# A change to a kernel

A Trainium2 kernel in Tile. Each change is traced through the code before it is run; then its result is given, and at the end why.

## The inputs

From the reference program:

~~~python
D_MODEL = 2048
BATCH = 1
SEQ = 256
DEPTH = 1
MIX_WIDTH = D_MODEL
CHUNK = 128
SGU_HEADS = 8
SGU_WIDTH = MIX_WIDTH // 2
SGU_HEAD_DIM = SGU_WIDTH // SGU_HEADS
RET_HEADS = 8
RET_WIDTH = MIX_WIDTH - SGU_WIDTH
RET_HEAD_DIM = RET_WIDTH // RET_HEADS
IN_WIDTH = 2 * SGU_WIDTH + 4 * RET_WIDTH
D_FF = ((8 * D_MODEL // 3 + 255) // 256) * 256
ROPE_BASE = 10000.0
EPS = 1e-6
kernel_name = "hybrid_sgu_retention_block"
_first_inputs = setup_inputs
_narrow_inputs = setup_inputs
_drawn_inputs = setup_inputs
def setup_inputs(seed: int = 0) -> dict:
    key = jax.random.key(seed)
    ks = jax.random.split(key, 18)
    f = jnp.float32
    n = lambda k, shape, s: jax.random.normal(k, shape, f) * s
    return {
        "x": jax.random.normal(ks[0], (BATCH, SEQ, D_MODEL), f),
        "norm1_g": 1.0 + n(ks[1], (DEPTH, D_MODEL), 0.02),
        "w_in": n(ks[2], (DEPTH, D_MODEL, IN_WIDTH), D_MODEL ** -0.5),
        "sgu_ln_g": 1.0 + n(ks[3], (DEPTH, SGU_HEADS, SGU_HEAD_DIM), 0.02),
        "sgu_ln_b": n(ks[4], (DEPTH, SGU_HEADS, SGU_HEAD_DIM), 0.02),
        "w_spatial": n(ks[5], (DEPTH, SGU_HEADS, CHUNK, CHUNK), CHUNK ** -0.5),
        "b_spatial": 1.0 + n(ks[6], (DEPTH, SGU_HEADS, CHUNK), 0.02),
        "ret_gn_g": 1.0 + n(ks[7], (DEPTH, RET_HEADS, RET_HEAD_DIM), 0.02),
        "ret_gn_b": n(ks[8], (DEPTH, RET_HEADS, RET_HEAD_DIM), 0.02),
        "w_out": n(ks[9], (DEPTH, MIX_WIDTH, D_MODEL), MIX_WIDTH ** -0.5),
        "norm2_g": 1.0 + n(ks[10], (DEPTH, D_MODEL), 0.02),
        "w_gate": n(ks[11], (DEPTH, D_MODEL, D_FF), D_MODEL ** -0.5),
        "w_up": n(ks[12], (DEPTH, D_MODEL, D_FF), D_MODEL ** -0.5),
        "w_down": n(ks[13], (DEPTH, D_FF, D_MODEL), D_FF ** -0.5),
        "final_norm_g": 1.0 + n(ks[14], (D_MODEL,), 0.02),
    }
def setup_inputs(seed=0):
    import zlib
    import numpy as np
    out = dict(_first_inputs(seed))
    spreads = {}
    factors = {'sgu_ln_g': 7.903,
     'sgu_ln_b': 7.821,
     'b_spatial': 5.05,
     'ret_gn_g': 8.0,
     'ret_gn_b': 8.0,
     'norm2_g': 5.061,
     'final_norm_g': 2.783}
    for name, (base, spread) in spreads.items():
        noise = np.random.default_rng([zlib.crc32(name.encode()), seed]).standard_normal(out[name].shape)
        drawn = base * np.exp(spread * noise) if base else spread * noise
        out[name] = __import__('jax').numpy.asarray(drawn.astype(out[name].dtype))
    for name, factor in factors.items():
        out[name] = (out[name] * factor).astype(out[name].dtype)
    return out
def setup_inputs(seed=0):
    out = dict(_narrow_inputs(seed))
    wider = {'sgu_ln_g': 4.13,
     'sgu_ln_b': 4.11,
     'b_spatial': 3.97,
     'ret_gn_g': 4.27,
     'ret_gn_b': 4.52,
     'final_norm_g': 3.13}
    for name, times in wider.items():
        mean = out[name].mean()
        out[name] = (mean + times * (out[name] - mean)).astype(out[name].dtype)
    return out
def setup_inputs(seed=0):
    import zlib
    import numpy as np
    out = dict(_drawn_inputs(seed))
    spreads = {}
    factors = {}
    for name, (base, spread) in spreads.items():
        noise = np.random.default_rng([zlib.crc32(name.encode()), seed]).standard_normal(out[name].shape)
        drawn = base * np.exp(spread * noise) if base else spread * noise
        out[name] = __import__('jax').numpy.asarray(drawn.astype(out[name].dtype))
    for name, factor in factors.items():
        out[name] = (out[name] * factor).astype(out[name].dtype)
    return out
~~~

## The kernel

This version passes the check below.

~~~python
import itertools
from contextlib import ExitStack
import concourse.bass as bass
import concourse.tile as tile
from concourse import mybir
from concourse._compat import with_exitstack
F32 = mybir.dt.float32
F32R = mybir.dt.float32r
I32 = mybir.dt.int32
AF = mybir.ActivationFunctionType
ALU = mybir.AluOpType
PSUM = bass.MemoryType.PSUM
P = 128
S = 256
NT = S // P
D = 2048
KD = D // P
H = 8
SGU = 1024
DFF = 5632
KF = DFF // P
NC = 512
HC = NC // P
NF = DFF // NC
EPS = 1e-6
PAD_BIG = 480
PAD_BASE = 40
SEVEN_GU = (1, 3, 5)
WARM = 10
@with_exitstack
def block_kernel(ctx: ExitStack, tc: tile.TileContext, a: dict, out: bass.AP):
    nc = tc.nc
    big = ctx.enter_context(tc.tile_pool(name="big", bufs=1))
    wp = ctx.enter_context(tc.tile_pool(name="wp", bufs=3))
    base = ctx.enter_context(tc.tile_pool(name="base", bufs=1))
    acc = ctx.enter_context(tc.tile_pool(name="acc", bufs=4, space=PSUM))
    sm = ctx.enter_context(tc.tile_pool(name="sm", bufs=4, space=PSUM))
    def mm(o, l, r, start, stop):
        nc.tensor.matmul(o, lhsT=l, rhs=r, start=start, stop=stop)
    def split(src, cols, step):
        parts = []
        for c in range(0, cols, step):
            hi = wp.tile([P, step], F32R, name="hi", bufs=4, padded_shape=[P, 1024])
            lo = wp.tile([P, step], F32R, name="lo", bufs=4, padded_shape=[P, 1024])
            nc.scalar.copy(hi, src[:, c:c + step])
            nc.vector.tensor_tensor(out=lo, in0=src[:, c:c + step], in1=hi.bitcast(F32), op=ALU.subtract)
            parts.append((hi, lo))
        return parts
    def load_piece(src, step=1024):
        raw = wp.tile([P, 2048], F32, name="raw", bufs=3)
        nc.sync.dma_start(raw, src)
        return split(raw, 2048, step)
    def rsqrt(v, n, pool):
        t = pool.tile([P, n], I32, name="rs_t", bufs=2, padded_shape=[P, 8])
        y = pool.tile([P, n], I32, name="rs_y", bufs=2, padded_shape=[P, 8])
        w = pool.tile([P, n], F32, name="rs_w", bufs=2, padded_shape=[P, 8])
        nc.vector.tensor_single_scalar(t, v.bitcast(I32), 1, op=ALU.logical_shift_right)
        nc.vector.tensor_scalar(out=y, in0=t, scalar1=-1.0, scalar2=float(0x5F3759DF), op0=ALU.mult, op1=ALU.add)
        yf = y.bitcast(F32)
        for i in range(3):
            r = pool.tile([P, n], F32, name="rs_r", bufs=6, padded_shape=[P, 8])
            nc.vector.tensor_tensor(out=w, in0=yf, in1=yf, op=ALU.mult)
            nc.vector.scalar_tensor_tensor(out=w, in0=w, scalar=-0.5, in1=v, op0=ALU.mult, op1=ALU.mult)
            nc.vector.scalar_tensor_tensor(out=r, in0=w, scalar=1.5, in1=yf, op0=ALU.add, op1=ALU.mult)
            yf = r
        return yf
    def row_rstd(parts, pool):
        n = parts.shape[1]
        v = pool.tile([P, 1], F32, name="rs_v", bufs=2)
        nc.vector.tensor_reduce(out=v, in_=parts[:, 0:n - 1], op=ALU.add, axis=mybir.AxisListType.X)
        nc.vector.tensor_scalar(out=v, in0=v, scalar1=1.0 / D, scalar2=EPS, op0=ALU.mult, op1=ALU.add)
        w = pool.tile([P, 1], F32, name="rs_u", bufs=2)
        nc.vector.tensor_scalar(
            out=w, in0=parts[:, n - 1:n], scalar1=1.0 / D, scalar2=v, op0=ALU.mult, op1=ALU.add)
        return rsqrt(w, 1, pool)
    big.tile([P, PAD_BIG], F32, name="pad_big")
    base.tile([P, PAD_BASE], F32, name="pad_base")
    x_sb = [big.tile([P, D], F32, name=f"x{n}") for n in range(NT)]
    hT = [big.tile([P, 4, 2 * S], F32R, name=f"hT{i}") for i in range(4)]
    mT = [big.tile([P, 4, 2 * S], F32R, name=f"mT{i}") for i in range(4)]
    head = base.tile([P, 2 * KD + 2 * S], F32, name="head")
    cols = head[:, 0:2 * KD]
    ident = base.tile([P, P], F32, name="ident")
    ones = base.tile([P, P], F32, name="ones")
    sq1 = base.tile([P, NT, 4], F32, name="sq1")
    sq2 = base.tile([P, NT, 4], F32, name="sq2")
    sq3 = base.tile([P, NT, 4], F32, name="sq3")
    def gemm_tok(lT, pieces, order, todo=(), apart=0):
        ps = [acc.tile([P, NC], F32, name="acc") for _ in range(NT)]
        todo = dict(todo)
        k_first, k_last = 4 * order[0], 4 * order[-1] + 3
        def row_tile(n, ks):
            for k, wh, wl in ks:
                ah = lT[k // 4][:, k % 4, n * P:(n + 1) * P]
                al = lT[k // 4][:, k % 4, S + n * P:S + (n + 1) * P]
                mm(ps[n], ah, wh, k == k_first, False)
                mm(ps[n], ah, wl, False, False)
                mm(ps[n], al, wh, False, k == k_last)
        kept = []
        for i, g in enumerate(order):
            for f in todo.get(i, ()):
                f()
            parts = pieces(g)
            per = 4 // len(parts)
            ks = [
                (4 * g + per * j + q, hi[:, q * NC:(q + 1) * NC], lo[:, q * NC:(q + 1) * NC])
                for j, (hi, lo) in enumerate(parts) for q in range(per)
            ]
            if i < len(order) - apart:
                for k in ks:
                    for n in range(NT):
                        row_tile(n, [k])
            else:
                kept += ks
        if kept:
            for n in range(NT):
                row_tile(n, kept)
        return ps
    p1 = ExitStack()
    mix = p1.enter_context(tc.tile_pool(name="mix", bufs=1))
    nc.vector.memset(ones, 1.0)
    for _ in range(WARM):
        ps = sm.tile([P, NC], F32, name="sm")
        mm(ps[:, 0:P], ones, ones, True, True)
    warm = mix.tile([P, 1], F32, name="warm")
    nc.scalar.activation(warm, ones[:, 0:1], AF.Silu)
    def work():
        return mix.tile([P, NC], F32, name="work", bufs=22)
    def const8():
        return mix.tile([P, H, P], F32, name="const8", bufs=2)
    first = []
    for g in range(4):
        raw = wp.tile([P, 2048], F32, name="raw", bufs=3)
        xt = [work() for _ in range(2)]
        for j in range(2):
            if g == 0 and j == 0:
                nc.sync.dma_start(head, a["head"])
                xt[0] = head[:, 2 * KD:2 * KD + 2 * S]
            else:
                nc.sync.dma_start(xt[j], a["xT"][2 * g + j])
            if g == 0:
                for c in range(2 * j, 2 * j + 2):
                    nc.sync.dma_start(raw[:, c * NC:(c + 1) * NC], a["w_in"][0, g][:, c * NC:(c + 1) * NC])
        if g > 0:
            nc.sync.dma_start(raw, a["w_in"][0, g])
        if g == 0:
            first += split(raw[:, 0:NC], NC, NC)
        for q in range(4):
            k = 4 * g + q
            src = xt[q // 2][:, q % 2 * S:(q % 2 + 1) * S]
            nc.scalar.activation(hT[g][:, q, 0:S], src, AF.Copy, scale=cols[:, k:k + 1])
            nc.vector.scalar_tensor_tensor(
                out=hT[g][:, q, S:2 * S], in0=src, scalar=cols[:, k:k + 1],
                in1=hT[g][:, q, 0:S].bitcast(F32), op0=ALU.mult, op1=ALU.subtract)
            if g == 0 and q < 3:
                first += split(raw[:, (q + 1) * NC:(q + 2) * NC], NC, NC)
        if g > 0:
            first.append(split(raw, 2048, NC if g == 1 else 1024))
    first = [first[0:4]] + first[4:]
    csn = mix.tile([P, NT, 2, 64], F32, name="csn")
    wsT, xi = const8(), const8()
    tril = mix.tile([P, P], F32, name="tril")
    vecs = mix.tile([P, 2 * H], F32, name="vecs")
    bs, zeta = vecs[:, 0:H], vecs[:, H:2 * H]
    gains = {}
    def load_x():
        for n in range(NT):
            nc.sync.dma_start(x_sb[n], a["x"][n * P:(n + 1) * P])
        nc.sync.dma_start(csn, a["csn"])
    def load_gains(i):
        gains[i] = mix.tile([P, 2, SGU], F32, name="gains")
        nc.sync.dma_start(gains[i], a["gains"][2 * i:2 * i + 2].partition_broadcast(P))
    def load_sgu():
        nc.sync.dma_start(wsT, a["wsT"])
        nc.sync.dma_start(tril, a["tril"])
        nc.sync.dma_start(vecs, a["vecs"])
        nc.gpsimd.tensor_tensor(out=wsT, in0=wsT, in1=tril.unsqueeze(1).broadcast_to([P, H, P]), op=ALU.mult)
    def load_xi():
        nc.sync.dma_start(ident, a["ident"])
        nc.sync.dma_start(xi, a["xi"].partition_broadcast(P))
    def load_decay():
        st["decay"] = const8()
        nc.sync.dma_start(st["decay"], a["decay"])
    def sumsq(src, dst):
        junk = wp.tile([P, NC], mybir.dt.bfloat16, name="junk", bufs=1)
        nc.scalar.activation(junk, src, AF.Square, accum_out=dst)
    rstd1, cosr, sinr, nsinr = [], [], [], []
    def stats1():
        for n in range(NT):
            for c in range(4):
                sumsq(x_sb[n][:, c * NC:(c + 1) * NC], sq1[:, n, c:c + 1])
            r = base.tile([P, 1], F32, name=f"rstd1_{n}")
            nc.vector.tensor_copy(r, row_rstd(sq1[:, n, :], base))
            rstd1.append(r)
            for lst, src, f in ((cosr, csn[:, n, 0, :], 1.0), (sinr, csn[:, n, 1, :], 1.0), (nsinr, csn[:, n, 1, :], -1.0)):
                t = mix.tile([P, 64], F32, name=f"rot{len(cosr)}{len(sinr)}{len(nsinr)}")
                nc.vector.tensor_scalar(out=t, in0=src, scalar1=r, scalar2=f, op0=ALU.mult, op1=ALU.mult)
                lst.append(t)
    def w_in_pieces(c):
        if c == 0:
            return lambda g: first[g]
        return lambda g: load_piece(a["w_in"][c, g])
    def heads(t):
        return t.rearrange("p (h d) -> p h d", h=HC)
    def norm_heads(src, dst, gi, half):
        st = mix.tile([P, HC, 6], F32, name="st", bufs=2)
        mv = mix.tile([P, HC, 2], F32, name="mv", bufs=2)
        v = mix.tile([P, HC], F32, name="var", bufs=2)
        for h in range(HC):
            nc.vector.bn_stats(out=st[:, h, :], in_=src[:, h * P:(h + 1) * P])
        for h in range(HC):
            nc.vector.bn_aggr(out=mv[:, h, :], in_=st[:, h, :])
        nc.vector.tensor_scalar(out=v, in0=mv[:, :, 1], scalar1=EPS, scalar2=None, op0=ALU.add)
        r = rsqrt(v, HC, mix)
        for h in range(HC):
            nc.vector.tensor_scalar(
                out=dst[:, h * P:(h + 1) * P], in0=src[:, h * P:(h + 1) * P],
                scalar1=mv[:, h, 0:1], scalar2=r[:, h:h + 1], op0=ALU.subtract, op1=ALU.mult)
        cs = slice(half * NC, (half + 1) * NC)
        nc.gpsimd.tensor_tensor(out=dst, in0=dst, in1=gains[gi][:, 0, cs], op=ALU.mult)
        nc.gpsimd.tensor_tensor(out=dst, in0=dst, in1=gains[gi][:, 1, cs], op=ALU.add)
    st = {}
    def scaled(ps, n):
        t = work()
        nc.scalar.activation(t, ps, AF.Copy, scale=rstd1[n])
        return t
    def evac_vs(half, ps):
        for n in range(NT):
            st["vs", half, n] = scaled(ps[n], n)
    def norm_vs(half):
        for n in range(NT):
            t = st["vs", half, n]
            norm_heads(t, t, 0, half)
    def evac_rot(key, half, ps):
        for n in range(NT):
            t = work()
            u = work()
            shape = [P, HC, 2, 64]
            p4, t4, u4 = (z.rearrange("p (h e d) -> p h e d", h=HC, e=2) for z in (ps[n], t, u))
            nc.vector.tensor_tensor(
                out=t4, in0=p4, in1=cosr[n].unsqueeze(1).unsqueeze(1).broadcast_to(shape), op=ALU.mult)
            half_shape = [P, HC, 64]
            nc.vector.tensor_tensor(
                out=u4[:, :, 0, :], in0=p4[:, :, 1, :], in1=nsinr[n].unsqueeze(1).broadcast_to(half_shape), op=ALU.mult)
            nc.vector.tensor_tensor(
                out=u4[:, :, 1, :], in0=p4[:, :, 0, :], in1=sinr[n].unsqueeze(1).broadcast_to(half_shape), op=ALU.mult)
            nc.gpsimd.tensor_tensor(out=t, in0=t, in1=u, op=ALU.add)
            st[key, half, n] = t
    def evac_vr(half, ps):
        for n in range(NT):
            t = scaled(ps[n], n)
            st["vr", half, n] = t
        z = work()
        nc.gpsimd.tensor_tensor(
            out=heads(z), in0=heads(st["vr", half, 0]),
            in1=zeta[:, half * HC:(half + 1) * HC].unsqueeze(2).broadcast_to([P, HC, P]), op=ALU.mult)
        st["vz", half] = z
    def evac_g(half, ps):
        for n in range(NT):
            t = work()
            nc.scalar.activation(t, ps[n], AF.Silu, scale=rstd1[n])
            nc.vector.tensor_tensor(out=t, in0=t, in1=st["on", half, n], op=ALU.mult)
            st["y", H // HC + half, n] = t
    def evac_u(half, ps):
        for n in range(NT):
            t = work()
            nc.vector.scalar_tensor_tensor(
                out=t, in0=ps[n], scalar=rstd1[n], in1=st["mb", half, n], op0=ALU.mult, op1=ALU.mult)
            st["y", half, n] = t
    def sgu(half):
        for n in range(NT):
            ps = sm.tile([P, NC], F32, name="sm")
            v = st["vs", half, n]
            for h in range(HC):
                mm(ps[:, h * P:(h + 1) * P], wsT[:, half * HC + h, :], v[:, h * P:(h + 1) * P], True, True)
            t = work()
            nc.vector.tensor_tensor(
                out=heads(t), in0=heads(ps),
                in1=bs[:, half * HC:(half + 1) * HC].unsqueeze(2).broadcast_to([P, HC, P]), op=ALU.add)
            st["mb", half, n] = t
    def turn(key, half):
        for n in range(NT):
            ps = sm.tile([P, NC], F32, name="sm")
            src = st[key, half, n]
            for h in range(HC):
                nc.tensor.transpose(ps[:, h * P:(h + 1) * P], src[:, h * P:(h + 1) * P], ident)
            t = work()
            nc.scalar.copy(t, ps)
            st[key + "T", half, n] = t
            if key == "q" and n == 1:
                t = work()
                nc.vector.tensor_tensor(
                    out=heads(t), in0=heads(ps), in1=xi[:, half * HC:(half + 1) * HC, :], op=ALU.mult)
                st["qx", half] = t
    def scores(half):
        for n in range(NT):
            ps = sm.tile([P, NC], F32, name="sm")
            q, k = st["qT", half, n], st["kT", half, n]
            for h in range(HC):
                hs = slice(h * P, (h + 1) * P)
                mm(ps[:, hs], k[:, hs], q[:, hs], True, True)
            t = work()
            nc.vector.tensor_tensor(
                out=heads(t), in0=heads(ps), in1=st["decay"][:, half * HC:(half + 1) * HC, :], op=ALU.mult)
            st["sc", half, n] = t
        ps = sm.tile([P, NC], F32, name="sm")
        for h in range(HC):
            hs = slice(h * P, (h + 1) * P)
            mm(ps[:, hs], st["k", half, 0][:, hs], st["vz", half][:, hs], True, True)
        t = work()
        nc.scalar.copy(t, ps)
        st["kv", half] = t
    def attend(half):
        for n in range(NT):
            ps = sm.tile([P, NC], F32, name="sm")
            for h in range(HC):
                hs = slice(h * P, (h + 1) * P)
                mm(ps[:, hs], st["sc", half, n][:, hs], st["vr", half, n][:, hs], True, n == 0)
                if n == 1:
                    mm(ps[:, hs], st["qx", half][:, hs], st["kv", half][:, hs], False, True)
            t = work()
            norm_heads(ps, t, 1, half)
            st["on", half, n] = t
    def turn_y(quarter):
        for n in range(NT):
            ps = sm.tile([P, NC], F32, name="sm")
            src = st["y", quarter, n]
            for h in range(HC):
                nc.tensor.transpose(ps[:, h * P:(h + 1) * P], src[:, h * P:(h + 1) * P], ident)
            hi = mT[quarter][:, :, n * P:(n + 1) * P]
            lo = mT[quarter][:, :, S + n * P:S + (n + 1) * P]
            nc.scalar.copy(hi, heads(ps))
            nc.vector.tensor_tensor(out=lo, in0=heads(ps), in1=hi.bitcast(F32), op=ALU.subtract)
    plan = [
        (lambda ps: evac_vs(0, ps), {}),
        (lambda ps: evac_vs(1, ps), {2: [load_x], 3: [stats1]}),
        (lambda ps: evac_rot("q", 0, ps), {1: [lambda: load_gains(0), lambda: norm_vs(0)], 2: [load_sgu], 3: [load_xi]}),
        (lambda ps: evac_rot("k", 0, ps), {0: [lambda: norm_vs(1)], 1: [lambda: sgu(0)], 2: [lambda: turn("q", 0)]}),
        (lambda ps: evac_vr(0, ps), {0: [lambda: sgu(1)], 1: [load_decay], 2: [lambda: turn("k", 0)], 3: [lambda: load_gains(1)]}),
        (lambda ps: evac_rot("q", 1, ps), {2: [lambda: scores(0)]}),
        (lambda ps: evac_rot("k", 1, ps), {2: [lambda: attend(0), lambda: turn("q", 1)]}),
        (lambda ps: evac_vr(1, ps), {2: [lambda: turn("k", 1)]}),
        (lambda ps: evac_g(0, ps), {2: [lambda: scores(1)]}),
        (lambda ps: evac_g(1, ps), {2: [lambda: attend(1), lambda: turn_y(2)]}),
        (lambda ps: evac_u(0, ps), {2: [lambda: turn_y(3)]}),
        (lambda ps: evac_u(1, ps), {2: [lambda: turn_y(0)]}),
    ]
    waiting = None
    for i, (evac, todo) in enumerate(plan):
        if i == 1:
            todo[3].append(waiting)
        ps = gemm_tok(hT, w_in_pieces(i), range(4), todo)
        if i == 0:
            waiting = lambda ps=ps, evac=evac: evac(ps)
        else:
            evac(ps)
    h2 = hT
    def residual1(c, n, ps, sq):
        xs = x_sb[n][:, c * NC:(c + 1) * NC]
        nc.vector.tensor_tensor(out=xs, in0=ps, in1=xs, op=ALU.add)
        sumsq(xs, sq[:, n, c:c + 1])
    def residual(c, ps, sq):
        for n in range(NT):
            residual1(c, n, ps[n], sq)
    def sums_of(x11, x12, x21, x22, dst):
        t = ff.tile([P, 4, P], F32, name="sums", bufs=1)
        nc.vector.tensor_tensor(out=t[:, 0, :], in0=x21, in1=x22, op=ALU.add)
        nc.vector.tensor_tensor(out=t[:, 1, :], in0=x21, in1=x11, op=ALU.subtract)
        nc.vector.tensor_tensor(out=t[:, 2, :], in0=t[:, 0, :], in1=x11, op=ALU.subtract)
        nc.vector.tensor_tensor(out=t[:, 3, :], in0=x12, in1=t[:, 2, :], op=ALU.subtract)
        nc.scalar.copy(dst[:, 0, :, :], t)
        nc.vector.tensor_tensor(out=dst[:, 1, :, :], in0=t, in1=dst[:, 0, :, :].bitcast(F32), op=ALU.subtract)
    def turn_x(c):
        for half in range(2):
            ps = sm.tile([P, NC], F32, name="sm")
            for j in range(2):
                k = 4 * c + 2 * half + j
                for n in range(NT):
                    nc.tensor.transpose(
                        ps[:, j * S + n * P:j * S + (n + 1) * P], x_sb[n][:, k * P:(k + 1) * P], ident)
            for j in range(2):
                k = 4 * c + 2 * half + j
                g2 = cols[:, KD + k:KD + k + 1]
                src = ps[:, j * S:(j + 1) * S]
                nc.scalar.activation(h2[c][:, 2 * half + j, 0:S], src, AF.Copy, scale=g2)
                nc.vector.scalar_tensor_tensor(
                    out=h2[c][:, 2 * half + j, S:2 * S], in0=src, scalar=g2,
                    in1=h2[c][:, 2 * half + j, 0:S].bitcast(F32), op0=ALU.mult, op1=ALU.subtract)
            p = 2 * c + half
            if p in SEVEN_GU:
                hf = ff.tile([P, 2, S], F32, name="hf", bufs=1)
                for j in range(2):
                    g2 = cols[:, KD + 2 * p + j:KD + 2 * p + j + 1]
                    nc.scalar.activation(hf[:, j, :], ps[:, j * S:(j + 1) * S], AF.Copy, scale=g2)
                sums_of(hf[:, 0, 0:P], hf[:, 1, 0:P], hf[:, 0, P:], hf[:, 1, P:], h2s[p])
    for c in range(4):
        todo = {3: [lambda: turn_y(1)]} if c == 0 else {2: [lambda: turn_x(c - 1)]}
        ps = gemm_tok(mT, lambda g: load_piece(a["w_out"][c, g]), [2, 3, 0, 1], todo)
        residual(c, ps, sq2)
        if c == 0:
            p1.close()
            ff = ctx.enter_context(tc.tile_pool(name="ff", bufs=1))
            h2s = {p: ff.tile([P, 2, 4, P], F32R, name=f"h2s{p}") for p in SEVEN_GU}
    af = [ff.tile([P, 4, S], F32, name=f"af{j}") for j in range(NF)]
    rstd2 = []
    def pair_classic(src):
        return load_piece(src)
    odd = itertools.count()
    def pair_seven(src):
        raw = wp.tile([P, 2048], F32, name="raw", bufs=3)
        nc.sync.dma_start(raw, src)
        b12, b22, b21 = raw[:, 0:NC], raw[:, 2 * NC:3 * NC], raw[:, 3 * NC:]
        t = big.tile([P, 4 * NC], F32, name=f"mT{next(odd) % 2}")
        t13, t24 = t[:, 0:2 * NC], t[:, 2 * NC:]
        (plain,) = split(raw[:, NC:3 * NC], 2 * NC, 2 * NC)
        nc.vector.tensor_tensor(
            out=t13.rearrange("p (b c) -> p b c", b=2), in0=b12.unsqueeze(1).broadcast_to([P, 2, NC]),
            in1=raw[:, NC:3 * NC].rearrange("p (b c) -> p b c", b=2), op=ALU.subtract)
        nc.vector.tensor_tensor(out=t24[:, 0:NC], in0=b22, in1=t13[:, 0:NC], op=ALU.subtract)
        nc.vector.tensor_tensor(out=t24[:, NC:], in0=b21, in1=t24[:, 0:NC], op=ALU.subtract)
        (one,) = split(t13, 2 * NC, 2 * NC)
        (last,) = split(b21, NC, NC)
        (two,) = split(t24, 2 * NC, 2 * NC)
        cut = lambda part, h: tuple(x[:, h * NC:(h + 1) * NC] for x in part)
        return {1: cut(plain, 0), 3: cut(plain, 1), 5: cut(one, 0), 7: cut(one, 1),
                6: cut(two, 0), 4: cut(two, 1), 2: cut(last, 0)}
    def three(bank, left, right, start, stop):
        (lh, ll), (rh, rl) = left, right
        mm(bank, lh, rh, start, False)
        mm(bank, lh, rl, False, False)
        mm(bank, ll, rh, False, stop)
    odd_quad = itertools.count()
    def quad(src, order, seven, left, forms, todo=(), apart=0):
        todo = dict(todo)
        bank = {k: acc.tile([P, NC], F32, name="acc") for k in ("11", "12", "21", "22")}
        begun, mixed = set(), {}
        last7 = max([i for i, p in enumerate(order) if p in seven], default=-1)
        classic_left = [p for p in order if p not in seven]
        if seven:
            for k in (1, 5, 7, 6):
                bank[k] = sm.tile([P, NC], F32, name="sm")
        where = {1: 1, 2: "11", 3: "12", 4: "21", 5: 5, 6: 6, 7: 7}
        def go(b, l, r, stop):
            three(bank[b], l, r, b not in begun, stop)
            begun.add(b)
        kept = []
        for i, p in enumerate(order):
            for f in todo.get(i, ()):
                f()
            if p in seven:
                right = pair_seven(src(p))
                for k in (1, 3, 5, 7, 2, 6, 4) if i else (1, 5, 7, 6, 3, 2, 4):
                    whole = i == len(order) - 1 if isinstance(where[k], str) else i == last7
                    go(where[k], forms(p, k), right[k], whole)
                if i == last7:
                    t = big.tile([P, 4, NC], F32, name=f"mT{2 + next(odd_quad) % 2}")
                    t1, v, w, z = (t[:, i, :] for i in range(4))
                    nc.scalar.copy(t1, bank[1])
                    nc.vector.tensor_tensor(out=v, in0=bank[6], in1=t1, op=ALU.add)
                    nc.vector.tensor_tensor(out=w, in0=bank[5], in1=v, op=ALU.add)
                    nc.vector.tensor_tensor(out=z, in0=bank[7], in1=w, op=ALU.add)
                    nc.vector.tensor_tensor(out=v, in0=bank[7], in1=v, op=ALU.add)
                    mixed = {"11": t1, "12": w, "21": v, "22": z}
                continue
            (h0, l0), (h1, l1) = pair_classic(src(p))
            cut = lambda h, l, c: (h[:, c * NC:(c + 1) * NC], l[:, c * NC:(c + 1) * NC])
            right = {"12": cut(h0, l0, 0), "11": cut(h0, l0, 1), "22": cut(h1, l1, 0), "21": cut(h1, l1, 1)}
            todo_rows = [(p, right, i == len(order) - 1)]
            if i >= len(order) - apart:
                kept += todo_rows
                if i < len(order) - 1:
                    continue
                todo_rows, kept = kept, []
            for r in "12":
                for p_, right_, end in todo_rows:
                    for m in "12":
                        for c in "12":
                            go(r + c, left(p_, r + m), right_[m + c], end and m == "2")
        return bank, mixed
    def left_of(hi_lo):
        def left(p, rm):
            r, m = int(rm[0]) - 1, int(rm[1]) - 1
            return hi_lo(2 * p + m, r)
        return left
    def h2_at(k, r):
        h = h2[k // 4][:, k % 4, :]
        return h[:, r * P:(r + 1) * P], h[:, S + r * P:S + (r + 1) * P]
    h2_left = left_of(h2_at)
    def h2_forms(p, k):
        if k in (1, 2, 4):
            return h2_left(p, {1: "11", 2: "12", 4: "22"}[k])
        j = {5: 0, 7: 1, 6: 2, 3: 3}[k]
        return h2s[p][:, 0, j, :], h2s[p][:, 1, j, :]
    def finish_up(j, bank, mixed):
        rows = []
        for r in range(NT):
            g, u = bank[f"{r + 1}1"], bank[f"{r + 1}2"]
            if mixed:
                gs, us = mixed[f"{r + 1}1"], mixed[f"{r + 1}2"]
                nc.vector.tensor_tensor(out=gs, in0=g, in1=gs, op=ALU.add)
                nc.vector.tensor_tensor(out=us, in0=u, in1=us, op=ALU.add)
                g, u = gs, us
            sg = ff.tile([P, NC], F32, name="sg", bufs=2)
            t = u if mixed else ff.tile([P, NC], F32, name="ar", bufs=4)
            nc.scalar.activation(sg, g, AF.Silu, scale=rstd2[r])
            nc.vector.scalar_tensor_tensor(out=t, in0=u, scalar=rstd2[r], in1=sg, op0=ALU.mult, op1=ALU.mult)
            rows.append(t)
        return rows
    def turn_a(j, rows):
        for half in range(2):
            ps = sm.tile([P, NC], F32, name="sm")
            for q in range(2):
                f = 2 * half + q
                for n in range(NT):
                    nc.tensor.transpose(ps[:, q * S + n * P:q * S + (n + 1) * P], rows[n][:, f * P:(f + 1) * P], ident)
            nc.scalar.copy(af[j][:, 2 * half:2 * half + 2, :], ps.rearrange("p (q t) -> p q t", q=2))
    def norm2():
        for n in range(NT):
            r = base.tile([P, 1], F32, name=f"rstd2_{n}")
            nc.vector.tensor_copy(r, row_rstd(sq2[:, n, :], base))
            rstd2.append(r)
    waiting = None
    for j in range(NF):
        todo = {}
        if j == 0:
            todo[5] = [lambda: turn_x(3), norm2]
        else:
            todo[6] = [waiting]
        bank, mixed = quad(lambda p: a["w_gu"][j, p], range(KD // 2), SEVEN_GU, h2_left, h2_forms, todo)
        rows = finish_up(j, bank, mixed)
        waiting = lambda j=j, rows=rows: turn_a(j, rows)
    gf = big.tile([P, D], F32, name="hT3")
    nc.gpsimd.dma_start(gf, a["gf"].partition_broadcast(P))
    def a_split():
        made = {}
        def at(k, r):
            j = k // 4
            if j not in made:
                h = big.tile([P, 2, 4, S], F32R, name=f"hT{next(odd) % 3}")
                hi, lo = h[:, 0], h[:, 1]
                nc.scalar.copy(hi, af[j])
                nc.vector.tensor_tensor(out=lo, in0=af[j], in1=hi.bitcast(F32), op=ALU.subtract)
                made[j] = hi, lo
            return tuple(x[:, k % 4, r * P:(r + 1) * P] for x in made[j])
        return left_of(at)
    for c in range(2):
        todo = {6: [waiting]} if c == 0 else {}
        bank, _ = quad(lambda p: a["w_down"][c, p], range(KF // 2), (), a_split(), None, todo, 2 if c else 0)
        for n in range(NT):
            for m in range(2):
                residual1(2 * c + m, n, bank[f"{n + 1}{m + 1}"], sq3)
        if c == 0:
            for m in range(2):
                for n in range(NT):
                    xs = x_sb[n][:, m * NC:(m + 1) * NC]
                    nc.gpsimd.tensor_tensor(out=xs, in0=xs, in1=gf[:, m * NC:(m + 1) * NC], op=ALU.mult)
    for n in range(NT):
        r = row_rstd(sq3[:, n, :], base)
        for c in (0, 2, 1, 3):
            xs = x_sb[n][:, c * NC:(c + 1) * NC]
            if c >= 2:
                nc.vector.scalar_tensor_tensor(
                    out=xs, in0=xs, scalar=r, in1=gf[:, c * NC:(c + 1) * NC], op0=ALU.mult, op1=ALU.mult)
            elif c == 0:
                nc.scalar.activation(xs, xs, AF.Copy, scale=r)
            else:
                nc.scalar.activation(xs, xs, AF.Copy, scale=r)
            nc.sync.dma_start(out[n * P:(n + 1) * P, c * NC:(c + 1) * NC], xs)
_PLAN = [2, 3, 4, 6, 8, 5, 7, 9, 10, 11, 0, 1]
def _chunks(w, order=None):
    k, n = w.shape
    w = w.reshape(k // 512, 4, P, n // NC, NC)
    if order is not None:
        w = w[:, :, :, order]
    return w.transpose(3, 0, 2, 1, 4).reshape(n // NC, k // 512, P, 4 * NC)
def _pairs(w1, w2):
    import numpy as np
    k, n = w1.shape
    w = np.stack([np.asarray(v).reshape(k // 256, 2, P, n // NC, NC) for v in (w2, w1)])
    return w.transpose(4, 1, 3, 2, 0, 5).reshape(n // NC, k // 256, P, 4 * NC)
def _constants():
    import numpy as np
    f = np.float32
    half = P // 2
    e = (np.arange(half, dtype=f) / f(half)).astype(np.float64)
    inv = (f(1) / np.power(10000.0, e).astype(f)).astype(f)
    ang = np.arange(S, dtype=f)[:, None] * inv[None, :]
    csn = np.stack([np.cos(ang), np.sin(ang)], axis=1).astype(f)
    csn = csn.reshape(NT, P, 2, half).transpose(1, 0, 2, 3)
    lg = np.log1p(-np.exp2(-5.0 - np.arange(H)))
    idx = np.arange(P, dtype=np.float64)
    diff = idx[None, :] - idx[:, None]
    scale = P ** -0.5
    decay = np.where(diff[:, None, :] >= 0, np.exp(np.maximum(diff, 0)[:, None, :] * lg[None, :, None]), 0.0) * scale
    zeta = np.exp((P - 1.0 - idx)[:, None] * lg[None, :]) * scale
    xi = np.exp((idx + 1.0)[None, :] * lg[:, None])
    return {
        "csn": csn,
        "decay": decay.astype(f),
        "zeta": zeta.astype(f),
        "xi": xi.astype(f),
        "tril": (diff >= 0).astype(f),
        "ident": np.eye(P, dtype=f),
    }
def kernel(x, norm1_g, w_in, sgu_ln_g, sgu_ln_b, w_spatial, b_spatial, ret_gn_g, ret_gn_b,
           w_out, norm2_g, w_gate, w_up, w_down, final_norm_g):
    import numpy as np
    import concourse.bacc as bacc
    from concourse.bass_utils import run_bass_kernel_spmd
    c = _constants()
    x2 = np.asarray(x)[0]
    xT = x2.T.reshape(KD // 2, 2, P, S).transpose(0, 2, 1, 3).reshape(KD // 2, P, 2 * S)
    def col(v):
        return np.asarray(v).reshape(KD, P).T
    arrays = {
        "x": x2,
        "xT": xT,
        "head": np.concatenate([col(norm1_g[0]), col(norm2_g[0]), xT[0]], axis=1),
        "w_in": _chunks(np.asarray(w_in)[0], _PLAN),
        "w_out": _chunks(np.asarray(w_out)[0]),
        "w_gu": _pairs(np.asarray(w_gate)[0], np.asarray(w_up)[0]),
        "w_down": _pairs(*(np.asarray(w_down)[0].reshape(DFF, 2, 2, NC)[:, :, i].reshape(DFF, D // 2) for i in range(2))),
        "wsT": np.asarray(w_spatial)[0].transpose(2, 0, 1),
        "vecs": np.concatenate([np.asarray(b_spatial)[0].T, c["zeta"]], axis=1),
        "gains": np.stack([np.asarray(v)[0].reshape(SGU) for v in (sgu_ln_g, sgu_ln_b, ret_gn_g, ret_gn_b)]),
        "gf": np.asarray(final_norm_g),
        "csn": c["csn"],
        "decay": c["decay"],
        "xi": c["xi"],
        "tril": c["tril"],
        "ident": c["ident"],
    }
    nc = bacc.Bacc("TRN2", target_bir_lowering=False, num_devices=1)
    feeds, args = {}, {}
    for name, v in arrays.items():
        v = np.ascontiguousarray(v)
        feeds[f"in_{name}"] = v
        args[name] = nc.dram_tensor(f"in_{name}", v.shape, mybir.dt.from_np(v.dtype), kind="ExternalInput").ap()
    out = nc.dram_tensor("out_0", (S, D), F32, kind="ExternalOutput").ap()
    with tile.TileContext(nc) as tc:
        block_kernel(tc, args, out)
    r = run_bass_kernel_spmd(nc, [feeds], core_ids=[0])
    return r.results[0]["out_0"].reshape(1, S, D)
~~~

## The check

Each version is built for the chip and then run in the instruction-level simulator with its race detector on. The run must end, and the outputs must be finite and agree with the reference within bounds. A version can fail by a data race, a semaphore race, a deadlock, NaN or inf, wrong values, a read of memory that it has not written, or a refusal by the build. The simulator fills memory that was never written with NaN and refuses most reads of bytes that still belong to an earlier tile. Tile gives a tile its slot at its first write; tiles of one tag take their slots in the order in which the code first writes them, while other ready work may be reordered; a deadlock over slots is found when the kernel is built.

## Change 1, to the kernel above

~~~diff
--- before.py
+++ after.py
@@ -25,7 +25,8 @@
 EPS = 1e-6
 PAD_BIG = 480
 PAD_BASE = 40
-SEVEN_GU = (1, 3, 5)
+SEVEN_GU = (1, 3, 4, 6)
+SEVEN_DOWN = (2, 6, 10, 14, 18)
 WARM = 10
 @with_exitstack
 def block_kernel(ctx: ExitStack, tc: tile.TileContext, a: dict, out: bass.AP):
@@ -363,11 +364,12 @@
         for n in range(NT):
             residual1(c, n, ps[n], sq)
     def sums_of(x11, x12, x21, x22, dst):
-        t = ff.tile([P, 4, P], F32, name="sums", bufs=1)
-        nc.vector.tensor_tensor(out=t[:, 0, :], in0=x21, in1=x22, op=ALU.add)
-        nc.vector.tensor_tensor(out=t[:, 1, :], in0=x21, in1=x11, op=ALU.subtract)
-        nc.vector.tensor_tensor(out=t[:, 2, :], in0=t[:, 0, :], in1=x11, op=ALU.subtract)
-        nc.vector.tensor_tensor(out=t[:, 3, :], in0=x12, in1=t[:, 2, :], op=ALU.subtract)
+        t = ff.tile([P, 4, P], F32, name="sg", bufs=2)
+        nc.vector.tensor_tensor(out=t[:, 0, :], in0=x22, in1=x21, op=ALU.subtract)
+        nc.vector.tensor_tensor(out=t[:, 1, :], in0=x11, in1=x21, op=ALU.subtract)
+        nc.vector.scalar_tensor_tensor(
+            out=t[:, 2, :], in0=t[:, 0, :], scalar=-1.0, in1=x11, op0=ALU.mult, op1=ALU.subtract)
+        nc.vector.tensor_tensor(out=t[:, 3, :], in0=x12, in1=t[:, 2, :], op=ALU.add)
         nc.scalar.copy(dst[:, 0, :, :], t)
         nc.vector.tensor_tensor(out=dst[:, 1, :, :], in0=t, in1=dst[:, 0, :, :].bitcast(F32), op=ALU.subtract)
     def turn_x(c):
@@ -388,7 +390,7 @@
                     in1=h2[c][:, 2 * half + j, 0:S].bitcast(F32), op0=ALU.mult, op1=ALU.subtract)
             p = 2 * c + half
             if p in SEVEN_GU:
-                hf = ff.tile([P, 2, S], F32, name="hf", bufs=1)
+                hf = ff.tile([P, 2, S], F32, name="sg", bufs=2)
                 for j in range(2):
                     g2 = cols[:, KD + 2 * p + j:KD + 2 * p + j + 1]
                     nc.scalar.activation(hf[:, j, :], ps[:, j * S:(j + 1) * S], AF.Copy, scale=g2)
@@ -406,21 +408,23 @@
     def pair_classic(src):
         return load_piece(src)
     odd = itertools.count()
-    def pair_seven(src):
+    def begin_seven(src):
         raw = wp.tile([P, 2048], F32, name="raw", bufs=3)
         nc.sync.dma_start(raw, src)
-        b12, b22, b21 = raw[:, 0:NC], raw[:, 2 * NC:3 * NC], raw[:, 3 * NC:]
-        t = big.tile([P, 4 * NC], F32, name=f"mT{next(odd) % 2}")
-        t13, t24 = t[:, 0:2 * NC], t[:, 2 * NC:]
+        t = big.tile([P, 4, NC], F32, name=f"mT{next(odd) % 2}")
+        nc.scalar.copy(t[:, 0:2, :], raw[:, NC:3 * NC].rearrange("p (b c) -> p b c", b=2))
+        nc.gpsimd.dma_start(t[:, 0:2, :], src[:, 0:NC].unsqueeze(1).broadcast_to([P, 2, NC]), accum_op=ALU.add)
+        return raw, t
+    def pair_seven(raw, t):
+        t = t.rearrange("p b c -> p (b c)")
+        b22, b21 = raw[:, 2 * NC:3 * NC], raw[:, 3 * NC:]
+        t1, t2, t4 = t[:, 0:NC], t[:, 2 * NC:3 * NC], t[:, 3 * NC:]
         (plain,) = split(raw[:, NC:3 * NC], 2 * NC, 2 * NC)
-        nc.vector.tensor_tensor(
-            out=t13.rearrange("p (b c) -> p b c", b=2), in0=b12.unsqueeze(1).broadcast_to([P, 2, NC]),
-            in1=raw[:, NC:3 * NC].rearrange("p (b c) -> p b c", b=2), op=ALU.subtract)
-        nc.vector.tensor_tensor(out=t24[:, 0:NC], in0=b22, in1=t13[:, 0:NC], op=ALU.subtract)
-        nc.vector.tensor_tensor(out=t24[:, NC:], in0=b21, in1=t24[:, 0:NC], op=ALU.subtract)
-        (one,) = split(t13, 2 * NC, 2 * NC)
         (last,) = split(b21, NC, NC)
-        (two,) = split(t24, 2 * NC, 2 * NC)
+        nc.vector.tensor_tensor(out=t2, in0=b22, in1=t1, op=ALU.add)
+        nc.vector.tensor_tensor(out=t4, in0=b21, in1=t2, op=ALU.add)
+        (one,) = split(t[:, 0:2 * NC], 2 * NC, 2 * NC)
+        (two,) = split(t[:, 2 * NC:], 2 * NC, 2 * NC)
         cut = lambda part, h: tuple(x[:, h * NC:(h + 1) * NC] for x in part)
         return {1: cut(plain, 0), 3: cut(plain, 1), 5: cut(one, 0), 7: cut(one, 1),
                 6: cut(two, 0), 4: cut(two, 1), 2: cut(last, 0)}
@@ -435,7 +439,6 @@
         bank = {k: acc.tile([P, NC], F32, name="acc") for k in ("11", "12", "21", "22")}
         begun, mixed = set(), {}
         last7 = max([i for i, p in enumerate(order) if p in seven], default=-1)
-        classic_left = [p for p in order if p not in seven]
         if seven:
             for k in (1, 5, 7, 6):
                 bank[k] = sm.tile([P, NC], F32, name="sm")
@@ -443,13 +446,15 @@
         def go(b, l, r, stop):
             three(bank[b], l, r, b not in begun, stop)
             begun.add(b)
-        kept = []
+        kept, ahead = [], {}
         for i, p in enumerate(order):
+            if i + 1 < len(order) and order[i + 1] in seven:
+                ahead[order[i + 1]] = begin_seven(src(order[i + 1]))
             for f in todo.get(i, ()):
                 f()
             if p in seven:
-                right = pair_seven(src(p))
-                for k in (1, 3, 5, 7, 2, 6, 4) if i else (1, 5, 7, 6, 3, 2, 4):
+                right = pair_seven(*ahead.pop(p))
+                for k in (1, 3, 2, 5, 7, 6, 4):
                     whole = i == len(order) - 1 if isinstance(where[k], str) else i == last7
                     go(where[k], forms(p, k), right[k], whole)
                 if i == last7:
@@ -498,7 +503,7 @@
             if mixed:
                 gs, us = mixed[f"{r + 1}1"], mixed[f"{r + 1}2"]
                 nc.vector.tensor_tensor(out=gs, in0=g, in1=gs, op=ALU.add)
-                nc.vector.tensor_tensor(out=us, in0=u, in1=us, op=ALU.add)
+                nc.vector.tensor_tensor(out=us, in0=u, in1=us, op=ALU.subtract)
                 g, u = gs, us
             sg = ff.tile([P, NC], F32, name="sg", bufs=2)
             t = u if mixed else ff.tile([P, NC], F32, name="ar", bufs=4)
@@ -525,7 +530,7 @@
         if j == 0:
             todo[5] = [lambda: turn_x(3), norm2]
         else:
-            todo[6] = [waiting]
+            todo[7] = [waiting]
         bank, mixed = quad(lambda p: a["w_gu"][j, p], range(KD // 2), SEVEN_GU, h2_left, h2_forms, todo)
         rows = finish_up(j, bank, mixed)
         waiting = lambda j=j, rows=rows: turn_a(j, rows)
@@ -543,9 +548,29 @@
                 made[j] = hi, lo
             return tuple(x[:, k % 4, r * P:(r + 1) * P] for x in made[j])
         return left_of(at)
+    def a_forms(left):
+        made = {}
+        def forms(p, k):
+            if k in (1, 2, 4):
+                return left(p, {1: "11", 2: "12", 4: "22"}[k])
+            if p not in made:
+                made[p] = ff.tile([P, 2, 4, P], F32R, name=f"h2s{SEVEN_GU[len(made) % len(SEVEN_GU)]}")
+                q = 2 * p % 4
+                x0, x1 = af[p // 2][:, q, :], af[p // 2][:, q + 1, :]
+                sums_of(x0[:, 0:P], x1[:, 0:P], x0[:, P:], x1[:, P:], made[p])
+            j = {5: 0, 7: 1, 6: 2, 3: 3}[k]
+            return made[p][:, 0, j, :], made[p][:, 1, j, :]
+        return forms
     for c in range(2):
-        todo = {6: [waiting]} if c == 0 else {}
-        bank, _ = quad(lambda p: a["w_down"][c, p], range(KF // 2), (), a_split(), None, todo, 2 if c else 0)
+        todo = {7: [waiting]} if c == 0 else {}
+        left = a_split()
+        bank, mixed = quad(
+            lambda p: a["w_down"][c, p], range(KF // 2), SEVEN_DOWN, left, a_forms(left), todo, 2 if c else 0)
+        for n in range(NT):
+            for m in range(2):
+                xs = x_sb[n][:, (2 * c + m) * NC:(2 * c + m + 1) * NC]
+                nc.vector.tensor_tensor(
+                    out=xs, in0=xs, in1=mixed[f"{n + 1}{m + 1}"], op=ALU.subtract if m else ALU.add)
         for n in range(NT):
             for m in range(2):
                 residual1(2 * c + m, n, bank[f"{n + 1}{m + 1}"], sq3)
~~~

### Trace

1. The diff, hunk by hunk.
 - Constants: `SEVEN_GU` goes from (1, 3, 5) to (1, 3, 4, 6); `SEVEN_DOWN` is new.
 - `sums_of`: new signs, temporary moved to tag `sg`.
 - `turn_x`: `hf` moved to tag `sg`.
 - `pair_seven` is divided: `begin_seven` loads `raw`, copies two blocks into a tile of tag `mT0`/`mT1`, and adds b12 by an accumulating DMA; `pair_seven` does the rest.
 - `quad`: `classic_left` goes, `ahead` prefetches one pair, and one new product order replaces the two.
 - `finish_up`: subtract for the up half.
 - Gate/up loop: the waiting turn moves from `todo[6]` to `todo[7]`; `todo[5]` stays.
 - Down: `a_forms`, seven products on five pairs, `mixed` folded into `x_sb`.

2. Space. Tags `sums` (4·128·4 = 2048 B) and `hf` (2·256·4 = 2048 B) go. `SEVEN_GU` has four members, so one more `h2s` tile is made: 2·4·128·4 = 4096 B. The net is 0 bytes. `sg` slots are 2048 B, which both new users fill exactly. The `mT` tile is 4·512·4 = 8192 B, the same as its tag's [P, 4, 512]. Space is not the fault.

3. Do the new signs still give the product? The right forms are 1: b11, 2: b21, 3: b22, 5: b11+b12, 7: b12+b22, 6: b11+b12+b22, 4: the sum of all four. The left forms are 5: x22−x21, 7: x11−x21, 6: x21−x22−x11, 3: x12+x21−x22−x11.
 - P1+P5+P6 = x21b22 − x22b22 − x11b12 − x11b22. P3 minus this is x11b12 + x12b22, which is C12.
 - P1+P6+P7 = x21b11 − x22b11 − x22b12 − x22b22. Adding P4 gives x21b11 + x22b21, which is C21.
 - P1+P5+P6+P7 = −x22b22 − x21b12, and subtracting it gives C22.
 - C11 = P1+P2 as before.
 Columns "r2" are subtracted in `finish_up` and by `op=ALU.subtract if m else ALU.add`. The algebra holds.

4. Is the accumulating DMA legal and ordered? It is issued from `nc.gpsimd`; the Trainium skill ties accumulate during DMA to the GpSimd path. The destination [P, 2, NC] names each element once, and the repeat is on the source, which is allowed. The ScalarE copy into the same bytes, the DMA and the later VectorE reads all go through tile `t`, so tracked dependencies order them.

5. `ahead`: `begin_seven(src(order[i + 1]))` runs at trip i for i+1. Pair 0 is in neither seven tuple, so every `ahead.pop(p)` finds its entry: 1 at trip 0, 3 at trip 2, 4 at trip 3, 6 at trip 5. `raw` has three slots; two are live at most around these trips in first-write order. Closed.

6. PSUM in `quad`. `acc` has 4 slots for "11", "12", "21", "22"; `sm` has `bufs=4`, and `for k in (1, 5, 7, 6): bank[k] = sm.tile(...)` names four tiles of it. At j = 0 trip 0 is classic and writes the `acc` banks only. At trip 1 `go(1, ...)`, `go(5, ...)`, `go(7, ...)`, `go(6, ...)` make the first writes of the four `sm` tiles. All four `sm` slots are then taken.

7. When are they released? Their last readers sit under `if i == last7`: `nc.scalar.copy(t1, bank[1])` and the three-way sums over `bank[6]`, `bank[5]`, `bank[7]`. Before the change `last7` was max index of (1, 3, 5) = 5. Now it is 6. So the four slots stay held until the pair-6 products have been added and read.

8. Who else takes `sm` before that? `todo[5] = [lambda: turn_x(3), norm2]` at j = 0 is unchanged. `turn_x(3)` does `ps = sm.tile(...)` twice, so its transposes are the fifth and sixth first writes of the tag in this quad. They come after the four banks in code order, hence cannot take a slot ahead of them.

9. Can trip 6 finish without `turn_x(3)`? `turn_x(c)` for c = 3 writes `h2[3]` (k = 12 to 15) and, at half 0, p = 2·3+0 = 6, which is now in `SEVEN_GU`, so `sums_of(..., h2s[6])`. The earlier calls in the `w_out` loop are `turn_x(c - 1)` at c = 1, 2, 3, that is chunks 0, 1, 2; none fills `h2[3]`. At trip 6 `forms(6, 1)` gives `h2_left(6, "11")`, which reads `h2[12 // 4]` = `h2[3]`; forms 5, 7, 6, 3 read `h2s[6]`. Each pair-6 product thus needs `turn_x(3)`.

10. How did the old version escape? There too the request at `todo[5]` came with all four slots held, but `last7` was 5 and pair 5 needs `h2[2]` and `h2s[5]`, both from `turn_x(2)`. The pair-5 matmuls were ready, could go ahead of the blocked transposes, the banks were read, and slots came free. Pair 6 was classic and came after. The new tuple removes exactly this way out.

11. The cycle now: transposes of `turn_x(3)` wait for an `sm` slot; the slot waits for the reads under `i == last7`; these wait for the pair-6 matmuls into banks 1, 5, 7, 6; these wait for `h2[3]` and `h2s[6]`, which come from `turn_x(3)`. Reordering ready work cannot help, since none of the four links is ready. `sm` has no fifth slot, and `acc` is another pool.

12. Remaining places. The move to `todo[7]` puts each `turn_a` after the last seven trip, so gate/up for j ≥ 1 is clear of this. In the down projection c = 0, `last7` is 18 and `turn_a(10)` at trip 7 asks for `sm` while held; its `af[10]` is first needed at p = 20, after pair 18, so it can slip and does not close a cycle. `h2s` reuse by `a_forms` is rewritten per pair under tracked tags.

13. Weighing. Algebra, space and the accumulating DMA hold. The slot cycle at j = 0, between trips 5 and 6, follows on every schedule and should be found when the kernel is built. Forecast: a deadlock over the `sm` slots.

Verdict before the run: it deadlocks (chance of passing: 4 in 100).

### Result

The version deadlocked.

~~~text
DeadlockException: Deadlock detected!
Tile hT3_7090 (needed by I-7091, InstDMACopy from kernel.py::538) is waiting for a slot of tag 'hT3' (without tag= or offset=, a tile's tag is its name) of pool 'big' (bufs=1); all of that tag's slots are held by hT3_77.
Tile sm_3411 (needed by I-3412, InstMatmult from kernel.py::381) is waiting for a slot of tag 'sm' (without tag= or offset=, a tile's tag is its name) of pool 'sm' (bufs=4); all of that tag's slots are held by sm_3202, sm_3203, sm_3204, sm_3205.
Tile raw_3696 (needed by I-3697, InstDMACopy from kernel.py::413) is waiting for a slot of tag 'raw' (without tag= or offset=, a tile's tag is its name) of pool 'wp' (bufs=3); all of that tag's slots are held by raw_3566, raw_3618, raw_3623.
Tile hi_3568 (needed by I-3570, InstTensorCopy from kernel.py::46) is waiting for a slot of tag 'hi' (without tag= or offset=, a tile's tag is its name) of pool 'wp' (bufs=4); all of that tag's slots are held by hi_3521, hi_3525, hi_3531, hi_3535.
If the tiles on a line above must be live at the same time, raise bufs= for their tag or give some of them another tag.
  line 665, in kernel: with tile.TileContext(nc) as tc:
~~~

## Trying a fix

Step 11 found this cycle. `sm_3411` is the transpose output of `turn_x(3)`; `sm_3202` to `sm_3205` are the seven-product banks held until trip 6. One cure is to let the chunk-3 turn precede their first writes at trip 1; undoing `SEVEN_GU` would drop the change's aim.

~~~diff
--- before.py
+++ after.py
@@ -529,5 +529,5 @@
         todo = {}
         if j == 0:
-            todo[5] = [lambda: turn_x(3), norm2]
+            todo[1] = [lambda: turn_x(3), norm2]
         else:
             todo[7] = [waiting]
~~~

At trip 1 the two `sm` tiles of `turn_x(3)` are first written before the four banks and need only `x_sb` chunk 3, complete after `residual(3)`. So `h2[3]` and `h2s[6]` exist before pair 6. No space is added, and `sg` still has two slots for `hf` and the sums. The remaining risks are `turn_a(10)` slipping past pair 18 in the down projection and errors from the added seven-product pairs; both look small. Chance of passing: 86 in 100.

The patched version passed the check.

The run confirms that the cycle is gone for the check, and that nothing behind it failed; the patched version was not run on a chip. The patch cures the fault and keeps all the seven-product pairs. It gives up the late place of `turn_x(3)` and `norm2` beside pair 5. "need only `x_sb` chunk 3" is too strong: the transposes also read `ident`. `turn_a(10)` still asks for `sm` while the banks hold all four slots; `todo[20]` would be a later place, not run.

## Why change 1 failed

The deciding rule is Tile's: a tile takes its slot at its first write, tiles of one tag in code order, and a tile waits until its tag has a free slot. A request made while all slots are held is harmless only if the work that frees one of them does not need its result. The tuple (1, 3, 5) protected the `todo[5]` line: of the `turn_x` calls, pair 5, the last seven-product pair, needs only `turn_x(2)`. With pair 6 in the tuple, the reads that free the four banks need the result of `turn_x(3)`, whose `sm` tiles wait for those same slots.

On a chip. The build stops while the instructions are being ordered, so no program exists and nothing reaches a chip.

On a chip. The build stops while the instructions are being ordered, so no program exists and nothing reaches a chip.

The trace in hindsight. The forecast was right. Step 9 decided it, with steps 7 and 8.

The sizes 2048, 4096 and 8192 bytes, the product signs, `last7` 5 against 6, and the `ahead` trips 0, 2, 3 and 5 hold when recounted.

Step 12's open point, `turn_a(10)` asking for `sm` before pair 18 while `af[10]` is first read at pair 20, is settled for the check: the patched version keeps that order and passes. The algebra and the accumulating DMA passed there too.

To carry over. When a change extends how long the tiles of a tag stay held, or changes what the work that frees them reads, list every tile of the same tag first written in that span, and check whether that work now needs the result of one of them.
